# A change to a kernel

A Trainium2 kernel in raw Bass. Each change is traced through the code before it is run; then its result is given, and at the end why.

## The inputs

From the reference program:

~~~python
D_MODEL = 1024
BATCH = 1
SEQ = 512
DEPTH = 2
NORM_EPS = 1e-6
D_FF = 2816
D_MIX = D_MODEL
MLA_HEADS = 8
MLA_NOPE_DIM = 64
MLA_ROPE_DIM = 32
MLA_V_DIM = 64
MLA_QK_DIM = MLA_NOPE_DIM + MLA_ROPE_DIM
MLA_Q_RANK = 256
MLA_KV_RANK = 128
MLA_WIDTH = MLA_HEADS * MLA_V_DIM
ROPE_THETA = 10000.0
Q_BLOCK = 128
CONV_WIDTH = D_MIX // 4
CONV_KERNEL = 31
HY_WIDTH = D_MIX - MLA_WIDTH - CONV_WIDTH
HY_ORDER = 2
HY_SHORT_KERNEL = 3
HY_EMB_DIM = 33
HY_FILTER_DIM = 64
HY_FAST_DECAY_PCT = 0.3
HY_SLOW_DECAY_PCT = 1.5
HY_DECAY_TARGET = 1e-2
HY_FILTER_OUT = HY_ORDER * 2 * HY_WIDTH
IN_MLA_Q = MLA_Q_RANK
IN_MLA_KV = MLA_KV_RANK
IN_MLA_KPE = MLA_ROPE_DIM
IN_CONV = 2 * CONV_WIDTH
IN_HY = (HY_ORDER + 1) * HY_WIDTH
OFF_Q = 0
OFF_KV = OFF_Q + IN_MLA_Q
OFF_KPE = OFF_KV + IN_MLA_KV
OFF_CONV = OFF_KPE + IN_MLA_KPE
OFF_HY = OFF_CONV + IN_CONV
IN_COLS = OFF_HY + IN_HY
DEPTH_2 = 1
MEM_LEN = 256
HEAD_DIM = 64
NSA_HEADS = 16
NSA_KV_GROUPS = 4
CMP_LEN = 32
CMP_STRIDE = 16
def setup_inputs(seed=0):
    out = dict(first_inputs(seed))
    for name, value in second_inputs(seed + 1).items():
        if name != "x":
            out[name + "_2"] = value
    return out
def setup_inputs(seed=0):
    import zlib
    import numpy as np
    out = dict(_drawn_inputs(seed))
    spreads = {}
    factors = {'conv_ln_b': 2.895,
     'hy_filt_freq': 5.54,
     'g_mix_2': 3.128,
     'cmp_pos_k_2': 64.0,
     'cmp_pos_v_2': 64.0,
     'b_rg_a_2': 33.855,
     'b_rg_i_2': 8.0,
     'g_mem_2': 8.0,
     'g_mlp_2': 10.204,
     'g_final_2': 8.065,
     'conv_b_2': 3.632}
    for name, (base, spread) in spreads.items():
        noise = np.random.default_rng([zlib.crc32(name.encode()), seed]).standard_normal(out[name].shape)
        drawn = base * np.exp(spread * noise) if base else spread * noise
        out[name] = __import__('jax').numpy.asarray(drawn.astype(out[name].dtype))
    for name, factor in factors.items():
        out[name] = (out[name] * factor).astype(out[name].dtype)
    return out
~~~

## The kernel

This version passes the check below. Parts that the changes do not touch are left out, as marked.

~~~python
import itertools
import math
from contextlib import ExitStack
import numpy as np
import concourse.bass as bass
from concourse import mybir
F32 = mybir.dt.float32
F32R = mybir.dt.float32r
I32 = mybir.dt.int32
ALU = mybir.AluOpType
ACT = mybir.ActivationFunctionType
AX = mybir.AxisListType
P = 128
T = 512
TB = T // P
# ... lines 16 to 26 left out
HYC = 256
# ... lines 28 to 31 left out
HD = 64
# ... lines 33 to 55 left out
    at, places = 0, {}
    for layer in range(DEPTH):
# ... lines 58 to 61 left out
        places[name] = at
        at += n
    return places, at
def stream():
    first = {8: 0, 10: 0, 12: 0}
# ... lines 67 to 71 left out
        for part in parts:
            add(8, per * part)
            add(part, 8)
    for _ in range(DEPTH):
# ... lines 76 to 81 left out
    at = {}
    for name, count in BLOCKS2:
        at[name] = first[8]
# ... lines 85 to 96 left out
    before = FIRST[s - 1] if s else 0
# ... lines 98 to 100 left out
class Walk:
    def __init__(self):
        self.n = self.m = self.aux = self.sq = self.norm = self.full = self.split = 0
        self.tables = self.hid = self.rope = self.unit = self.part = self.item = self.vec = self.act = self.loads = self.sums = self.gate = 0
# ... lines 105 to 108 left out
    def small(self):
        self.aux += 1
        self.m += 1
        return self.aux - 1, self.m - 1
    def bank(self):
        self.m += 1
        return self.m - 1
def at_turn(base, per, i):
    return base if i is None else i * per + base
def build(nc, d):
    places, ncols = column_places()
    plan, _ = stream()
    ctx = ExitStack()
    with ctx:
# ... lines 123 to 125 left out
        K1 = 1024
        KB2 = T * 4
        X_AT, U_AT, RING_AT = 0, 16 * K1, 48 * K1
        H_AT = 96 * K1
        TMP_AT = 144 * K1
        ROPE_AT = 166 * K1
        SMALL_AT = 170 * K1
# ... lines 133 to 144 left out
        sg = [place(f"sg{i}", [P, T], F32, TMP_AT + (7 + i) * KB2) for i in range(2)]
# ... lines 146 to 148 left out
        cols = place("cols", [P, ncols], F32, SMALL_AT)
        at = SMALL_AT + (ncols * 4 + 31) // 32 * 32
        ident = place("ident", [P, P], F32, at)
        ones = place("ones", [P, P], F32, at + 512)
# ... lines 153 to 158 stand in the diff
        R_AT = 175 * K1
        def mid(name, shape, at, dt=F32):
            return place(name, shape, dt, at)
        hm_q = mid("hm_q", [P, 4, T], R_AT)
# ... lines 163 to 165 left out
        hy = mid("hy", [P, 6, T], R_AT + 16 * K1)
        y_conv = mid("y_conv", [P, 2, T], R_AT + 28 * K1)
        PADW = T + TAPS - 1
        conv_pad = mid("conv_pad", [P, 2, PADW], H_AT + 19 * K1)
        f_w1 = mid("f_w1", [EMB, HYF], H_AT)
        f_w23 = mid("f_w23", [HYF, 2, HYF], H_AT + 256)
        f_w4 = mid("f_w4", [HYF, 1024], H_AT + 1 * K1)
        f_z = mid("f_z", [EMB, T], H_AT + 5 * K1)
        f_h = [mid(f"f_h{i}", [HYF, T], H_AT + (7 + 2 * i) * K1) for i in range(2)]
# ... lines 175 to 190 stand in the diff
        v_all = mid("v_all", [P, TB, T], H_AT + 38 * K1)
        kpe_r = mid("kpe_r", [P, T], H_AT + 46 * K1)
        w_qb = mid("w_qb", [P, 2, HEADS * QK], R_AT + 8 * K1)
        w_kvb = mid("w_kvb", [P, 2, T], R_AT + 16 * K1)
        pt = [mid(f"pt{i}", [P, 1, TB, P], U_AT + 2 * i * K1) for i in range(4)]
        y2 = mid("y2", [P, KC, T], R_AT)
        gm0 = mid("gm0", [P, 2, T], R_AT + 16 * K1)
        w_ra = mid("w_ra", [P, 2, KC, P], H_AT)
        xc = [mid(f"xc{i}", [P, T], H_AT + (8 + 2 * i) * K1) for i in range(2)]
        kx = mid("kx", [P, 2, MEM], H_AT + 12 * K1)
# ... lines 201 to 234 left out
        psum = ctx.enter_context(nc.psum_tensor("psum", [P, 8 * T], F32))
        banks = [psum[:, T * i:T * i + T] for i in range(8)]
        ring = banks[0:4]
        score = [psum[:, T * i:T * i + 2 * T].rearrange("p (b n) -> p b n", b=2) for i in (4, 2)]
# ... lines 239 to 251 left out
        aux_done = sem("aux_done")
        taken = [sem(f"taken{i}") for i in range(4)]
# ... lines 254 to 264 left out
        dve_link = sem("dve_link")
        vec_ready = sem("vec_ready")
# ... lines 267 to 269 left out
        s_max = sem("s_max")
        exp_done = sem("exp_done")
        p_norm = sem("p_norm")
        t_full = sem("t_full")
# ... lines 274 to 298 left out
        tables_in = sem("tables_in")
        out_ready = sem("out_ready")
        pool_tick = sem("pool_tick")
        act_tick = sem("act_tick")
        out_written = sem("out_written")
        block = ctx.enter_context(nc.Block())
# ... lines 305 to 310 stand in the diff
            hi = w_hi[n % SPLIT][:, 0:k * P].rearrange("p (k n) -> p k n", n=P)
            lo = w_lo[n % SPLIT][:, 0:k * P].rearrange("p (k n) -> p k n", n=P)
            return hi, lo
        SINES = (5, 7, 9)
        ORDER = range(TB)
        KEEP = [full[0], full[1], full[2], sg[0]]
        def unit(**kw):
            kw["rows"] = slice(HD * (kw["head"] % 2), HD * (kw["head"] % 2) + HD)
# ... lines 319 to 327 left out
        def nsa_units():
            out = []
            for hp in range(0, HEADS2, 2):
                g = hp // (HEADS2 // GROUPS)
                for i in ORDER:
                    n = P * (i + 1)
                    for h in (hp, hp + 1):
                        r = slice(HD * (h % 2), HD * (h % 2) + HD)
                        q = q2[r, h // 2, P * i:P * i + P]
                        out.append(unit(head=h, i=i, kind="pair", scale=HD ** -0.5, n=n, keep=prob2, pt=None,
# ... lines 338 to 340 left out
                                        gate=gates[:, i, 3 * h + 1:3 * h + 3]))
            return out
        def parts_of(units, s):
            return sum(len(u["v"]) for u in units[0:max(s, 0)])
        TURN, VALUES = 3, 4
        @block.sync
        def _(sp):
# ... lines 348 to 375 left out
        def _(pool):
            n = 0
            for k, first, count in plan:
                def split(j, i=None):
# ... lines 380 to 393 left out
                    for q in range(PIECES):
                        part = slice(q * size, q * size + size)
                        ins = pool.tensor_tensor(lo[:, part], raw[:, part], hi[:, part].bitcast(F32), ALU.subtract)
# ... lines 397 to 408 left out
        def _(pe):
            w = Walk()
            def open_bank(m, i=None):
                if i is not None or m >= 4:
                    pe.wait_ge(taken[m % 4], at_turn(m // 4, 1, i))
                return ring[m % 4]
# ... lines 415 to 430 left out
            def norm(tiles, size=T, split=True):
                m = w.bank()
                out = open_bank(m)
                for c in range(tiles):
                    pe.wait_ge(sq_ready, w.sq + 1)
                    pe.matmul(out[:, 0:size], ones[:, :], sq[w.sq % 2][:, 0:size], start=(c == 0),
                              stop=(c == tiles - 1)).then_inc(sq_used, 1)
                    w.sq += 1
                w.full += tiles
                w.norm += 1
                if split:
                    w.split += tiles
# ... lines 443 to 518 left out
            def pairs(units):
# ... lines 520 to 530 left out
                for s in range(steps + 2):
# ... lines 532 to 555 left out
                    def project(gap, gaps):
# ... lines 557 to 574 left out
                        at = end
# ... lines 576 to 615 left out
                    if last:
                        if first:
                            pe.wait_ge(o_taken, w.item)
                            g = last[0][0]["head"] // (HEADS2 // GROUPS)
                            pe.matmul(pair_out[:, :], v_cmp[:, g, :, :].rearrange("p e c -> p (e c)"),
                                      pt_c[:, :, :].rearrange("p c q -> p (c q)"), start=True, stop=False,
                                      skip_group_check=True)
                        pe.wait_ge(g_taken, turns)
                        for b in range(2):
                            for c in range(groups):
                                end = b == 1 and c == groups - 1
                                for e, (u, k) in enumerate(last):
                                    mm = pe.matmul(pair_out[u["rows"], P * u["i"]:P * u["i"] + P], u["v"][b][c],
                                                   pt2[:, (2 * e + b) * groups + c, :], start=False, stop=end,
                                                   skip_group_check=True)
# ... lines 631 to 637 left out
            def rope_product(raw, rows, cols_, m_raw):
# ... lines 639 to 642 left out
                pe.matmul(out[0:rows, 0:cols_], rot[0:rows, 0:rows], raw, start=True,
                          stop=True).then_inc(aux_done, 1)
                w.rope += 1
            def mixer(layer):
                norm_x()
                w.loads += 4
                for k in range(14):
                    of_u(u_arrives if k == 0 else None)
                    if k in SINES:
# ... lines 652 to 656 left out
                        else:
                            pe.wait_ge(act_ready, w.act + l)
                            lhs, rhs = f_w23[:, l - 1, :], f_h[(l - 1) % 2][:, :]
                        pe.matmul(open_bank(m)[0:HYF, :], lhs, rhs, start=True, stop=True).then_inc(aux_done, 1)
                w.act += 3
                w.vec += 3
                pe.wait_ge(act_ready, w.act)
# ... lines 664 to 704 stand in the diff
                w.vec += 16
                w.act += 2
                for o in range(2):
                    v0 = w.vec
                    if o == 1:
                        pe.wait_ge(vec_ready, v0)
                    jobs = []
                    for t in range(TB):
# ... lines 713 to 748 stand in the diff
                for t in range(TB):
                    a, m = w.small()
                    pe.matmul(open_bank(m)[:, :], kvn[:, 0, P * t:P * t + P], w_kvb[:, 1, :], start=True,
                              stop=True).then_inc(aux_done, 1)
                norm(2, split=False)
                for h in range(0, HEADS, 2):
                    a, m = w.small()
                    pe.matmul(open_bank(m)[:, :], w_kvb[:, 0, NOPE * h:NOPE * h + P], kvn[:, 0, :],
                              start=True, stop=True).then_inc(aux_done, 1)
# ... lines 758 to 827 left out
            for k in range(2):
# ... lines 829 to 832 left out
                for tc in range(2):
                    for c in range(KC):
                        for q, (a_, b_) in enumerate(((mem_hi, hi), (mem_lo, hi), (mem_hi, lo))):
                            mm = pe.matmul(out[:, P * tc:P * tc + P], a_[:, c, P * tc:P * tc + P], b_[:, c, :],
                                           start=(c == 0 and q == 0), stop=(c == KC - 1 and q == 2),
                                           skip_group_check=True)
# ... lines 839 to 959 left out
        def _(act):
# ... lines 961 to 963 left out
            def take(dst, src, m, func=ACT.Copy, **kw):
                return act.activation(dst, src, func, **kw).then_inc(taken[m % 4], 1)
# ... lines 966 to 973 left out
            def norm(srcs, dim, ready, highs=None, size=T, between=None):
                for c, s in enumerate(srcs):
                    ready(c)
                    if w.sq >= 2:
                        act.wait_ge(sq_used, w.sq - 1)
                    act.activation(sq[w.sq % 2][:, 0:size], s, ACT.Square).then_inc(sq_ready, 1)
                    w.sq += 1
                if between is not None:
                    between()
                m = w.bank()
                act.wait_ge(sq_used, w.sq)
                if w.norm:
                    act.wait_ge(rinv_ready, w.norm)
                take(std[:, 0:size], ring[m % 4][:, 0:size], m, ACT.Sqrt, scale=1.0 / dim, bias=col("eps", None, 0))
                w.norm += 1
                if highs is None:
                    w.full += len(srcs)
                else:
                    for dst in highs:
                        to_high(dst)
# ... lines 994 to 1048 left out
                    if per == 1:
                        w.act += part
                    w.n += 8
                    w.m += 8
# ... lines 1053 to 1067 stand in the diff
                        if k >= 4:
                            act.wait_ge(pv_done, k - 3)
                        for b in range(len(u["v"])):
                            act.wait_ge(t_full, p + b + 1)
                            nch, rows = len(u["chunks"]), u["chunks"][0][1]
# ... lines 1073 to 1078 stand in the diff
            def pairs(units):
                u0, p0, i0 = w.unit, w.part, w.item
                steps = len(units) // 2
                marks, m_out = {}, None
                turns = turns_before = 0
                for s in range(steps + 2):
# ... lines 1085 to 1114 left out
                    for e in range(2):
# ... lines 1116 to 1121 left out
                        if e == 0 and s < steps and units[2 * s]["i"] == 0:
                            act.wait_ge(c_less, units[2 * s]["head"] // 2 + 1)
                            act.activation(prob_c[:, :], prob_c[:, :], ACT.Exp, scale=HD ** -0.5).then_inc(c_exp, 1)
                        if s < steps:
                            u, k = units[2 * s + e], u0 + 2 * s + e
                            j, n_ = k % 8, u["n"]
                            keep, sc = u["keep"][k % 4], score[e]
                            act.wait_ge(s_max, k + 1)
                            if s >= 2:
                                act.wait_ge(g_turned, turns_before)
                            act.activation(e0[:, j, 0:1], nb[:, j, 1:2], ACT.Exp).then_inc(act_tick, 1)
                            for b in range(2):
                                act.activation(keep[b][:, 0:n_], sc[:, b, 0:n_], ACT.Exp, bias=nb[:, j, b:b + 1],
                                               scale=u["scale"], accum_out=sums[:, j, b:b + 1])\
                                   .then_inc(exp_done, 1)
                    turns_before = turns
                w.unit += len(units)
                w.part += parts_of(units, len(units))
                w.item += sum(u["closes"] for u in units)
            def small_done(a):
                act.wait_ge(aux_done, a + 1)
            def mixer(layer):
                norm_x(x_updated)
                if layer == 0:
                    act.wait_ge(vec_ready, w.vec + 1)
                    act.activation(sinq[0:QK, :], f_a[0:QK, :], ACT.Sin).then_inc(act_ready, 1)
                    act.wait_ge(vec_ready, w.vec + 2)
                    act.activation(cosq[0:QK, :], f_n[0:QK, :], ACT.Sin).then_inc(act_ready, 1)
                    w.vec += 2
                    w.act += 2
                small_load(f_w1[:, :], d["f_w1"][layer])
# ... lines 1153 to 1161 stand in the diff
                    if 2 <= k < 4:
                        done(n)
                        take(g_sig[:, k - 2, :], ring[m % 4][:, :], m, ACT.Sigmoid)
                    elif 4 <= k < 8:
                        done(n)
                        take(hm_q[:, k - 4, :], ring[m % 4][:, :], m)
                        latents.append(m)
                    if k in SINES:
                        l = SINES.index(k)
                        w.small()
                        act.wait_ge(vec_ready, w.vec + l + 1)
                        act.activation(f_h[l % 2][:, :], f_a[0:HYF, :], ACT.Sin).then_inc(act_ready, 1)
                w.vec += 3
                w.act += 3
                places_ = [w.small()[1] for _ in range(8)]
                for t in range(TB):
                    for o in range(2):
                        wait_taken(act, places_[2 * t + o])
                        if t:
                            act.wait_ge(sq_used, w.sq - 1)
                        act.activation(f_abs[o][:, :],
# ... lines 1183 to 1193 stand in the diff
                    w.small()
                    w.small()
                    if j == 0:
                        w.small()
                    elif j == 1:
                        norm([y_conv[:, t, :] for t in range(2)], CONVC,
                             lambda t: act.wait_ge(vec_ready, v0 + 1 + t))
                        w.full -= 2
                        for t in range(2):
                            act.wait_ge(vec_ready, v0 + 3 + t)
                            act.activation(y_conv[:, t, :], y_conv[:, t, :], ACT.Silu,
                                           bias=col("ln_b", layer, t)).then_inc(act_ready, 1)
                        w.act += 2
                    elif j == 2:
                        norm([hm_q[:, 0, :], hm_q[:, 1, :]], QRANK, lambda c: wait_taken(act, latents[c]))
                    else:
                        norm([hm_q[:, 2, :]], KVRANK, lambda c: wait_taken(act, latents[2]))
                w.vec += 16
                for o in range(2):
                    if o == 1:
                        act.wait_ge(vec_ready, w.vec)
                        small_load(w_kvb[:, :, :], d["w_kvb"][layer])
                    for t in range(TB):
                        a, m = w.small()
                        small_done(a)
                        take(v_tok[:, t, :], ring[m % 4][:, 0:HYC], m)
                    w.aux += TB
                    w.m += TB
                    if o == 0:
# ... lines 1223 to 1229 stand in the diff
                    act.activation(sq[w.sq % 2][:, :], hy[:, 4 + c, :], ACT.Square).then_inc(sq_ready, 1)
                    w.sq += 1
                for t in range(TB):
                    a, m = w.small()
                    small_done(a)
                    take(v_all[:, t, :], ring[m % 4][:, :], m)
                norm([], HYC, None)
# ... lines 1237 to 1279 left out
            u0 = w.full
# ... lines 1281 to 1289 left out
            v0 = w.vec
# ... lines 1291 to 1445 left out
        def _(dve):
            w = Walk()
            links = [0]
            def step(ins):
                links[0] += 1
                ins.then_inc(dve_link, 1)
                return links[0]
            def link(ins):
                dve.wait_ge(dve_link, step(ins))
            def done(n, i=None):
                dve.wait_ge(gemm_done, at_turn(n + 1, 4, i))
            def small_done(a):
                dve.wait_ge(aux_done, a + 1)
            def arrived(ins):
                w.vec += 1
                return ins.then_inc(vec_ready, 1)
            def norm(srcs, gains, outs=None, lows=None, highs=None, size=T, signal=None, gathered=False):
                m = w.bank()
                if not gathered:
                    w.sq += len(srcs)
                wait_taken(dve, m)
                if w.full:
                    dve.wait_ge(u_full, w.full)
                if w.hid:
                    dve.wait_ge(hid_full, w.hid)
                dve.reciprocal(rinv[:, 0:size], std[:, 0:size]).then_inc(rinv_ready, 1)
                w.norm += 1
                dve.wait_ge(rinv_ready, w.norm)
                count = len(srcs)
                for c in range(count + 1):
                    if c < count:
                        if outs is not None:
                            out = outs[c]
                        else:
                            out = full[(w.split + c) % 3][:, 0:size]
                            if w.split + c >= 3:
                                dve.wait_ge(u_ready, w.split + c - 2)
                        dve.scalar_tensor_tensor(out, srcs[c], gains(c), rinv[:, 0:size], ALU.mult,
                                                 ALU.mult).then_inc(signal or u_full, 1)
                    if c >= 1 and outs is None:
                        dve.wait_ge(u_hi_ready, w.split + c)
                        dve.tensor_tensor(lows[c - 1], full[(w.split + c - 1) % 3][:, 0:size],
                                          highs[c - 1].bitcast(F32), ALU.subtract).then_inc(u_ready, 1)
                w.full += count
                if outs is None:
                    w.split += count
# ... lines 1492 to 1649 left out
                        dve.tensor_scalar(nb[:, j, 0:1], mx[:, j, 0:1], -u["scale"], None, ALU.mult)\
# ... lines 1651 to 1667 left out
            def pairs(units, take_tile):
# ... lines 1669 to 1674 left out
                for s in range(steps + 2):
# ... lines 1676 to 1700 left out
                        dve.scalar_tensor_tensor(nb[:, j, 0:2], mx[:, j, 0:2], -u["scale"],
                                                 floors[:, 2 * u["i"]:2 * u["i"] + 2], ALU.mult, ALU.min)\
# ... lines 1703 to 1726 left out
                    if opening:
# ... lines 1728 to 1732 left out
                        gate = gates[:, :, 6 * hp:6 * hp + 6].rearrange("p t (e k) -> p t e k", k=3)[:, :, :, 0]
# ... lines 1734 to 1736 left out
                    for e in range(2 if s < steps else 0):
# ... lines 1738 to 1743 left out
                        for b in range(2):
                            keep = u["keep"][k % 4][b][:, 0:n]
                            dve.tensor_scalar(keep, keep, ri[:, j, b:b + 1], u["gate"][:, b:b + 1], ALU.mult,
                                              ALU.mult).then_inc(p_norm, 1)
                w.unit += len(units)
                w.part += parts_of(units, len(units))
            def mixer(layer):
                def c(name, k, rows=P):
                    return col(name, layer, k, rows)
# ... lines 1753 to 1765 left out
                def convolve(count):
                    for tap in range(taps[0], taps[0] + count):
                        for t in range(2):
# ... lines 1769 to 1774 left out
                            else:
                                ins = dve.scalar_tensor_tensor(acc, src, c("conv_w", TAPS * t + tap), acc,
# ... lines 1777 to 1782 left out
                for k in range(14):
# ... lines 1784 to 1798 left out
                    else:
# ... lines 1800 to 1805 left out
                        dve.scalar_tensor_tensor(hy[:, h, 0:T - 1], src[:, 1:T], c("short_w", 3 * h + 2),
                                                 hy[:, h, 0:T - 1], ALU.mult, ALU.add).then_inc(taken[m % 4], 1)
                        convolve(2)
                    if k in SINES:
                        l = SINES.index(k)
                        a, m = w.small()
                        small_done(a)
# ... lines 1813 to 1815 left out
                        dve.tensor_scalar(arg, ring[m % 4][0:HYF, :], c("fb", l, HYF), c("freq", 0, HYF),
                                          ALU.add, ALU.mult).then_inc(taken[m % 4], 1)
                        wait_taken(dve, m)
# ... lines 1819 to 1826 stand in the diff
                        small_done(a)
                        dve.tensor_tensor(filt[:, o, t, :, :].rearrange("p b c -> p (b c)"), ring[m % 4][:, :],
                                          decay[:, t, :], ALU.mult).then_inc(taken[m % 4], 1)
                    for m_ in (m - 1, m):
                        wait_taken(dve, m_)
                    step(dve.tensor_tensor(fsum[:, t, :, :], filt[:, :, t, 0, :], filt[:, :, t, 1, :], ALU.add))
                    dve.tensor_tensor(fdif[:, t, :, :], filt[:, :, t, 0, :], filt[:, :, t, 1, :], ALU.subtract)\
                       .then_inc(vec_ready, 2 if t < TB - 1 else 3)
# ... lines 1835 to 1858 stand in the diff
                            arrived(dve.scalar_tensor_tensor(y_conv[:, t, :], ring[m % 4][:, :], -1.0 / CONVC,
# ... lines 1860 to 1866 stand in the diff
                        dve.wait_ge(u_full, w.full)
                        dve.reciprocal(rinv[:, :], std[:, :]).then_inc(rinv_ready, 1)
                        w.norm += 1
                        dve.wait_ge(rinv_ready, w.norm)
                        for t in range(2):
# ... lines 1872 to 1881 stand in the diff
                dve.wait_ge(dve_link, links[0])
                w.vec += 1
                dve.sem_inc(vec_ready, 1)
# ... lines 1885 to 1905 stand in the diff
                    dve.wait_ge(vec_ready, w.vec)
                    dve.wait_ge(dve_link, links[0])
# ... lines 1908 to 1919 stand in the diff
                norm([hy[:, 4 + k, :] for k in range(2)], lambda k: c("g_out", 6 + k),
                     outs=[hy[:, 4 + k, :] for k in range(2)])
                w.aux += HEADS // 2
                w.m += HEADS // 2
                cos, sin = cosq[0:QK, :], sinq[0:QK, :]
                rotate(hm_q[0:QK, 3, :], [(kpe_r[0:QK, :], 0)], cos, sin, QK, T, None)
# ... lines 1926 to 1976 left out
            n0, m0, v0 = w.n, w.m, w.vec
# ... lines 1978 to 1991 left out
            for t in range(KC):
# ... lines 1993 to 2014 left out
                if t in (4, 5):
                    for c in range(4 * (t - 4), 4 * (t - 4) + 4):
                        ins = dve.scalar_tensor_tensor(mem_t[:, c, :], mem_t[:, c, :], col("g_mem", None, c),
# ... lines 2018 to 2143 left out
    cc, sc = tables(np.arange(NCMP) * 16 + 31, HD)
# ... lines 2145 to 2171 left out
        gate, up, down = (a[f"{name}_w_{x}"][i] for x in ("gate", "up", "down"))
        first = 0
        for part in PARTS:
# ... lines 2175 to 2201 left out
    first = 0
    for part in PARTS2:
# ... lines 2204 to 2209 left out
    cols = []
# ... lines 2211 to 2263 left out
~~~

## The check

Each version is built for the chip and then run in the instruction-level simulator with its race detector on. The run must end, and the outputs must be finite and agree with the reference within bounds. A version can fail by a data race, a semaphore race, a deadlock, NaN or inf, wrong values, a read of memory that it has not written, or a refusal by the build. The simulator fills memory that was never written with NaN and refuses most reads of bytes that still belong to an earlier tile. The race detector takes semaphore waits and drains, with what follows from them, as order. Queue order serves between TensorE's matmuls and transposes, except in the row-tile case below; on another engine it does not order a compute instruction's write after an earlier compute instruction's read, whatever the distance. It also counts as data races, when nothing orders them, two engines on one PSUM bank and 32-partition quadrant, reads included; two matmuls from different row tiles of one tiling mode into one bank and quadrant; and two Pool instructions in which different Q7 cores both read or both write the same 16 partitions, the cores being counted from each operand's start partition. A wait on an engine's compute instruction covers its earlier compute instructions. Most reads of SBUF or PSUM bytes last written under another tensor's name are refused, padding included.

## Change 1, to the kernel above

~~~diff
--- before.py
+++ after.py
@@ -153,6 +153,7 @@
         rot = place("rot", [P, P], F32, at + 1024)
         mx, nb, sums, e0, ri = (place(name, [P, 8, 8], F32, at + 1536 + 256 * k)
                                 for k, name in enumerate(("mx", "nb", "sums", "e0", "ri")))
+        weighed, inverse = mx[:, 0, :], nb[:, 0, :]
         mxc, sumc, ric, floors = (place(name, [P, 8], F32, at + 1536 + 5 * 256 + 32 * k)
                                   for k, name in enumerate(("mxc", "sumc", "ric", "floors")))
         assert at + 1536 + 5 * 256 + 4 * 32 <= 175 * K1
@@ -175,16 +176,18 @@
         f_n = mid("f_n", [P, T], H_AT + 11 * K1)
         f_a = mid("f_a", [P, T], H_AT + 13 * K1)
         f_abs = [mid(f"f_abs{i}", [P, T], H_AT + (15 + 2 * i) * K1) for i in range(2)]
-        spec = mid("spec", [P, 2, 4, 3, HYC], H_AT)
-        dft = mid("dft", [P, 2, TB, T], H_AT + 24 * K1)
+        spec = mid("spec", [P, 2, 2, 2, 2, HYC], H_AT)
+        dft = mid("dft", [P, 2, 2, 2, T // 2], H_AT + 24 * K1)
         decay = mid("decay", [P, TB, T], H_AT + 40 * K1)
         filt = mid("filt", [P, 2, TB, 2, HYC], U_AT)
         fsum = mid("fsum", [P, TB, 2, HYC], U_AT + 16 * K1)
         fdif = mid("fdif", [P, TB, 2, HYC], U_AT + 24 * K1)
-        idft = mid("idft", [P, 2, TB, T], U_AT)
+        idft = mid("idft", [P, 2, 2, T], U_AT)
+        v_pm = mid("v_pm", [P, 2, 2, HYC], U_AT + 8 * K1)
+        y_pm = mid("y_pm", [P, 2, 2, HYC], U_AT + 12 * K1)
         v_tok = mid("v_tok", [P, TB, HYC], U_AT + 16 * K1)
-        y_spec = mid("y_spec", [P, TB, 2, HYC], U_AT + 20 * K1)
-        prod = [mid(f"prod{i}", [P, 2, HYC], U_AT + (28 + 2 * i) * K1) for i in range(2)]
+        y_spec = mid("y_spec", [P, 2, 2, 2, HYC], U_AT + 20 * K1)
+        prod = mid("prod", [P, 2, 2, HYC], U_AT + 28 * K1)
         qn, kvn = hm_q[:, 0:2, :], hm_q[:, 2:3, :]
         q_all = mid("q_all", [P, HEADS, T], H_AT + 6 * K1)
         k_all = mid("k_all", [P, HEADS, T], H_AT + 22 * K1)
@@ -305,6 +308,10 @@
         def col(name, layer, k, rows=P):
             c = places[(name, layer) if layer is not None else name] + k
             return cols[0:rows, c:c + 1]
+        def parity(a):
+            return a.rearrange("p (q r) -> p r q", r=2)
+        def alternate(a, t):
+            return a.rearrange("p (j q r) -> p r j q", j=2, r=2)[:, t // 2, t % 2, :]
         def wait_taken(eng, m, i=None):
             eng.wait_ge(taken[m % 4], at_turn(m // 4 + 1, 1, i))
         def weights(n, k):
@@ -664,41 +671,45 @@
                 for t in range(TB):
                     for o in range(2):
                         a, m = w.small()
-                        pe.matmul(open_bank(m)[:, :], f_h[0][:, P * t:P * t + P],
+                        pe.matmul(open_bank(m)[:, :], alternate(f_h[0][:, :], t),
                                   f_w4[:, T * o:T * o + T], start=True, stop=True).then_inc(aux_done, 1)
-                outs = [open_bank(w.bank()) for _ in range(2)]
+                out = open_bank(w.bank())
                 for t in range(TB):
                     for o in range(2):
                         pe.wait_ge(sq_ready, w.sq + 1)
-                        for b in range(2):
-                            mm = pe.matmul(outs[o][:, 0:HYC], ones[:, :],
-                                           f_abs[o][:, HYC * b:HYC * b + HYC],
-                                           start=(t == 0 and b == 0), stop=(t == TB - 1 and b == 1))
+                        for c in range(2):
+                            for b in range(2):
+                                at = HYC * b + P * c
+                                mm = pe.matmul(out[:, 2 * o + c:2 * o + c + 1], f_abs[o][:, at:at + P], ones[:, 0:1],
+                                               start=(t == 0 and b == 0), stop=(t == TB - 1 and b == 1),
+                                               skip_group_check=True)
                         mm.then_inc(sq_used, 1)
                         w.sq += 1
-                w.tables += 3
+                w.tables += 7
                 pe.wait_ge(tables_in, 16 * (w.tables - 1))
                 pe.wait_ge(vec_ready, w.vec + 9)
-                for j in range(TB):
-                    for part, src in ((0, fsum), (1, fdif)):
+                for k in range(4):
+                    j, part = divmod(k, 2)
+                    src = (fsum, fdif)[part]
+                    for r in range(2):
                         a, m = w.small()
                         out = open_bank(m)
-                        for t in range(TB):
-                            mm = pe.matmul(out[:, :], dft[:, part, t, P * j:P * j + P],
-                                           src[:, t, :, :].rearrange("p o c -> p (o c)"),
-                                           start=(t == 0), stop=(t == TB - 1))
+                        for i in range(2):
+                            mm = pe.matmul(out[:, :], dft[:, r, part, i, P * j:P * j + P],
+                                           src[:, 2 * r + i, :, :].rearrange("p o c -> p (o c)"),
+                                           start=(i == 0), stop=(i == 1))
                         mm.then_inc(aux_done, 1)
-                    if j == 0:
+                    if k == 0:
                         pe.wait_ge(vec_ready, w.vec + 11)
                         a, m = w.small()
                         out = open_bank(m)
                         for t in range(2):
                             mm = pe.matmul(out[:, :], ones[:, :], y_conv[:, t, :], start=(t == 0), stop=(t == 1))
                         mm.then_inc(aux_done, 1)
-                    elif j == 1:
+                    elif k == 1:
                         norm(2, split=False)
                         w.full -= 2
-                    elif j == 2:
+                    elif k == 2:
                         norm(2, split=False)
                     else:
                         norm(1, split=False)
@@ -713,36 +724,37 @@
                         a, m = w.small()
                         out = open_bank(m)
                         for c in range(2):
-                            mm = pe.transpose(out[:, P * c:P * c + P], hy[:, 2 * o + c, P * t:P * t + P],
+                            mm = pe.transpose(out[:, P * c:P * c + P], alternate(hy[:, 2 * o + c, :], t),
                                               ident[:, :])
                         mm.then_inc(aux_done, 1)
                         jobs.append(m)
                     for m in jobs:
                         wait_taken(pe, m)
-                    for j in range(TB):
-                        a, m = w.small()
-                        out = open_bank(m)
-                        for part in range(2):
-                            for t in range(TB):
-                                mm = pe.matmul(out[:, HYC * part:HYC * part + HYC],
-                                               dft[:, part, t, P * j:P * j + P], v_tok[:, t, :],
-                                               start=(t == 0), stop=(t == TB - 1), skip_group_check=True)
-                        mm.then_inc(aux_done, 1)
+                    for j in range(2):
+                        for r in range(2):
+                            a, m = w.small()
+                            out = open_bank(m)
+                            for part in range(2):
+                                for i in range(2):
+                                    mm = pe.matmul(out[:, HYC * part:HYC * part + HYC],
+                                                   dft[:, r, part, i, P * j:P * j + P], v_tok[:, 2 * r + i, :],
+                                                   start=(i == 0), stop=(i == 1), skip_group_check=True)
+                            mm.then_inc(aux_done, 1)
                     if o == 0:
                         norm(2, split=False)
                         pe.wait_ge(tables_in, 16 * w.tables)
-                    for c in range(2):
-                        a, m = w.small()
-                        out = open_bank(m)
-                        for j in range(TB):
-                            if c == 0:
-                                pe.wait_ge(vec_ready, v0 + j + 1)
-                            for part in range(2):
-                                mm = pe.matmul(out[:, :], y_spec[:, j, part, P * c:P * c + P],
-                                               idft[:, part, j, :], start=(j == 0 and part == 0),
-                                               stop=(j == TB - 1 and part == 1))
-                        mm.then_inc(aux_done, 1)
-                    w.vec += TB + 2
+                    outs = [open_bank(w.small()[1]) for _ in range(2)]
+                    for j in range(2):
+                        pe.wait_ge(vec_ready, v0 + j + 1)
+                        for c in range(2):
+                            for r in range(2):
+                                for part in range(2):
+                                    mm = pe.matmul(outs[c][:, HYC * r:HYC * r + HYC], y_spec[:, j, r, part, P * c:P * c + P],
+                                                   parity(idft[:, part, j, :])[:, r, :], start=(j == 0 and part == 0),
+                                                   stop=(j == 1 and part == 1), skip_group_check=True)
+                            if j == 1:
+                                mm.then_inc(aux_done, 1)
+                    w.vec += 2 + 2
                 w.loads += 2
                 pe.wait_ge(small_in, 16 * w.loads)
                 pe.wait_ge(u_full, w.full)
@@ -1053,15 +1065,6 @@
             def attention(units):
                 u0, p0 = w.unit, w.part
                 for s in range(len(units) + TURN):
-                    if s < len(units):
-                        u, k = units[s], u0 + s
-                        n, j = u["n"], k % 8
-                        keep, sc = u["keep"][k % 4], score[s % 2]
-                        act.wait_ge(s_max, k + 1)
-                        if s >= 4:
-                            act.wait_ge(t_full, p0 + parts_of(units, s - 3))
-                        act.activation(keep[:, 0:n], sc[:, 0, 0:n], ACT.Exp, bias=nb[:, j, 0:1],
-                                       scale=u["scale"], accum_out=sums[:, j, 0:1]).then_inc(exp_done, 1)
                     if s >= TURN:
                         u, k = units[s - TURN], u0 + s - TURN
                         p = p0 + parts_of(units, s - TURN)
@@ -1073,6 +1076,15 @@
                             act.activation(u["pt"][k % 4][0:rows, b, 0:nch, :],
                                            turned[(p + b) % 2][0:rows, 0:P * nch]
                                            .rearrange("p (c q) -> p c q", q=P), ACT.Copy).then_inc(t_taken, 1)
+                    if s < len(units):
+                        u, k = units[s], u0 + s
+                        n, j = u["n"], k % 8
+                        keep, sc = u["keep"][k % 4], score[s % 2]
+                        act.wait_ge(s_max, k + 1)
+                        if s >= 4:
+                            act.wait_ge(t_full, p0 + parts_of(units, s - 3))
+                        act.activation(keep[:, 0:n], sc[:, 0, 0:n], ACT.Exp, bias=nb[:, j, 0:1],
+                                       scale=u["scale"], accum_out=sums[:, j, 0:1]).then_inc(exp_done, 1)
                 w.unit += len(units)
                 w.part += parts_of(units, len(units))
                 w.item += sum(u["closes"] for u in units)
@@ -1153,9 +1165,16 @@
                 small_load(f_w23[:, :, :], d["f_w23"][layer])
                 small_load(f_w4[:, :], d["f_w4"][layer])
                 small_load(f_z[:, :], d["f_z"])
-                act.dma_start(decay[:, :, :], d["decay"]).then_inc(tables_in, 16)
-                act.dma_start(dft[:, :, :, :], d["dft"]).then_inc(tables_in, 16)
-                w.tables += 3
+                for h in range(2):
+                    act.dma_start(decay[HD * h:HD * h + HD, :, :].rearrange("p (r j) f -> p r j f", r=2),
+                                  d["decay"].rearrange("(q r) (j h) f -> h q r j f", r=2, h=2)[h])\
+                       .then_inc(tables_in, 16)
+                for h in range(2):
+                    for r in range(2):
+                        act.dma_start(dft[HD * h:HD * h + HD, r, :, :, :],
+                                      d["dft"].rearrange("(q r) a (j h) f -> h r q a j f", r=2, h=2)[h, r, :, :, :, 0:T // 2])\
+                           .then_inc(tables_in, 16)
+                w.tables += 7
                 latents = []
                 for k in range(14):
                     n, m = w.gemm()
@@ -1183,11 +1202,10 @@
                                        filt[:, o, t, :, :].rearrange("p b c -> p (b c)"), ACT.Abs)\
                            .then_inc(sq_ready, 1)
                         w.sq += 1
-                for _ in range(2):
-                    w.bank()
+                w.bank()
                 act.wait_ge(sq_used, w.sq)
                 act.wait_ge(vec_ready, w.vec + 9)
-                act.dma_start(idft[:, :, :, :], d["idft"]).then_inc(tables_in, 16)
+                act.dma_start(idft[:, :, :, :], d["idft"][:, :, 0:2, :]).then_inc(tables_in, 16)
                 small_load(w_qb[:, :, :], d["w_qb"][layer])
                 v0 = w.vec + 11
                 for j in range(TB):
@@ -1223,7 +1241,7 @@
                         norm([y_conv[:, t, :] for t in range(2)], CONVC, lambda t: act.wait_ge(act_ready, w.act))
                     w.aux += 2
                     w.m += 2
-                    w.vec += TB + 2
+                    w.vec += 2 + 2
                 for c in range(2):
                     act.wait_ge(vec_ready, w.vec)
                     act.wait_ge(sq_used, w.sq - 1)
@@ -1819,8 +1837,8 @@
                         reduce_angle(arg, n_)
                         arrived(clamp_angle(arg))
                 w.act += 3
-                dve.wait_ge(tables_in, 16 * (w.tables + 2))
-                w.tables += 3
+                dve.wait_ge(tables_in, 16 * (w.tables + 6))
+                w.tables += 7
                 for t in range(TB):
                     for o in range(2):
                         a, m = w.small()
@@ -1835,24 +1853,23 @@
                     convolve(1)
                 w.vec += 9
                 convolve(TAPS - taps[0])
-                sums_at = [w.bank() for _ in range(2)]
+                m = w.bank()
                 w.sq += 2 * TB
-                rk = sg[0][:, :].rearrange("p (o c) -> p o c", o=2)
                 dve.wait_ge(sq_used, w.sq)
-                for o, m in enumerate(sums_at):
-                    dve.reciprocal(rk[:, o, :], ring[m % 4][:, 0:HYC]).then_inc(taken[m % 4], 1)
-                for m in sums_at:
-                    wait_taken(dve, m)
-                for j in range(TB):
-                    for part in range(2):
-                        a, m = w.small()
-                        small_done(a)
-                        src = ring[m % 4][:, :].rearrange("p (o c) -> p o c", o=2)
-                        if part == 0:
-                            step(dve.tensor_tensor(spec[:, :, j, 2, :], src, rk, ALU.mult))
-                        dve.tensor_tensor(spec[:, :, j, part, :], src, rk, ALU.mult).then_inc(taken[m % 4], 1)
+                link(dve.tensor_tensor(weighed[:, 0:4], ring[m % 4][:, 0:4],
+                                       cols[:, places["hy_d", layer]:places["hy_d", layer] + 4], ALU.mult))
+                dve.reciprocal(inverse[:, 0:4], ring[m % 4][:, 0:4]).then_inc(taken[m % 4], 1)
+                wait_taken(dve, m)
+                for k in range(4):
+                    j, part = divmod(k, 2)
+                    a, m_even = w.small()
+                    a, m = w.small()
+                    small_done(a)
+                    even, odd = (ring[m_ % 4][:, :].rearrange("p (o c) -> p o c", o=2) for m_ in (m_even, m))
+                    dve.tensor_tensor(spec[:, :, j, 0, part, :], even, odd, ALU.add).then_inc(taken[m_even % 4], 1)
+                    dve.tensor_tensor(spec[:, :, j, 1, part, :], even, odd, ALU.subtract).then_inc(taken[m % 4], 1)
                     m_spec = m
-                    if j == 0:
+                    if k == 0:
                         a, m = w.small()
                         small_done(a)
                         for t in range(2):
@@ -1860,7 +1877,7 @@
                                                              y_conv[:, t, :], ALU.mult, ALU.add))
                         dve.wait_ge(vec_ready, w.vec)
                         dve.sem_inc(taken[m % 4], 1)
-                    elif j == 1:
+                    elif k == 1:
                         m = w.bank()
                         w.sq += 2
                         wait_taken(dve, m)
@@ -1872,10 +1889,10 @@
                             arrived(dve.scalar_tensor_tensor(y_conv[:, t, :], y_conv[:, t, :], c("ln_g", t),
                                                              rinv[:, :], ALU.mult, ALU.mult))
                         w.act += 2
-                    elif j == 2:
+                    elif k == 2:
                         dve.wait_ge(vec_ready, w.vec)
-                        norm([hm_q[:, k, :] for k in range(2)], lambda k: c("g_q", k),
-                             outs=[qn[:, k, :] for k in range(2)])
+                        norm([hm_q[:, t, :] for t in range(2)], lambda t: c("g_q", t),
+                             outs=[qn[:, t, :] for t in range(2)])
                     else:
                         norm([hm_q[:, 2, :]], lambda k: c("g_kv", 0), outs=[kvn[:, 0, :]])
                 wait_taken(dve, m_spec)
@@ -1885,21 +1902,28 @@
                 for o in range(2):
                     w.aux += TB
                     w.m += TB
-                    for j in range(TB):
+                    for j in range(2):
+                        a, m_even = w.small()
                         a, m = w.small()
                         small_done(a)
-                        src = ring[m % 4][:, :].rearrange("p (h c) -> p h c", h=2)
+                        even, odd = (ring[m_ % 4][:, :].rearrange("p (h c) -> p h c", h=2) for m_ in (m_even, m))
                         if j:
                             dve.wait_ge(vec_ready, w.vec)
-                        step(dve.tensor_tensor(prod[0][:, :, :], src, spec[:, o, j, 0:2, :], ALU.mult))
-                        dve.tensor_tensor(prod[1][:, :, :], src, spec[:, o, j, 1:3, :], ALU.mult)\
-                           .then_inc(taken[m % 4], 1)
-                        dve.wait_ge(dve_link, links[0])
-                        step(dve.tensor_tensor(y_spec[:, j, 0, :], prod[0][:, 0, :], prod[0][:, 1, :],
-                                               ALU.subtract))
+                        dve.tensor_tensor(v_pm[:, 0, :, :], even, odd, ALU.add).then_inc(taken[m_even % 4], 1)
+                        dve.tensor_tensor(v_pm[:, 1, :, :], even, odd, ALU.subtract).then_inc(taken[m % 4], 1)
+                        wait_taken(dve, m_even)
                         wait_taken(dve, m)
-                        arrived(dve.tensor_tensor(y_spec[:, j, 1, :], prod[1][:, 0, :], prod[1][:, 1, :],
-                                                  ALU.add))
+                        k_ = spec[:, o, j, :, :, :]
+                        step(dve.tensor_tensor(prod[:, :, :, :].rearrange("p s h c -> p s (h c)"),
+                                               v_pm[:, :, :, :].rearrange("p s h c -> p s (h c)"),
+                                               k_.rearrange("p s h c -> p s (h c)"), ALU.mult))
+                        step(dve.tensor_tensor(y_pm[:, :, 1, :], v_pm[:, :, 0, :], k_[:, :, 1, :], ALU.mult))
+                        link(dve.tensor_tensor(y_pm[:, :, 0, :], v_pm[:, :, 1, :], k_[:, :, 0, :], ALU.mult))
+                        link(dve.tensor_tensor(y_pm[:, :, 1, :], y_pm[:, :, 1, :], y_pm[:, :, 0, :], ALU.add))
+                        link(dve.tensor_tensor(y_pm[:, :, 0, :], prod[:, :, 0, :], prod[:, :, 1, :], ALU.subtract))
+                        step(dve.tensor_tensor(y_spec[:, j, 0, :, :], y_pm[:, 0, :, :], y_pm[:, 1, :, :], ALU.add))
+                        arrived(dve.tensor_tensor(y_spec[:, j, 1, :, :], y_pm[:, 0, :, :], y_pm[:, 1, :, :],
+                                                  ALU.subtract))
                     if o == 0:
                         norm([y_conv[:, k, :] for k in range(2)], lambda k: c("g_out", 4 + k),
                              outs=[y_conv[:, k, :] for k in range(2)])
@@ -1908,12 +1932,14 @@
                     for ch in range(2):
                         a, m = w.small()
                         small_done(a)
-                        tmp = prod[ch][:, :, :].rearrange("p h c -> p (h c)")
-                        dve.scalar_tensor_tensor(tmp, hy[:, 2 * o + ch, :], c("hy_d", 2 * o + ch),
-                                                 ring[m % 4][:, :], ALU.mult, ALU.add).then_inc(taken[m % 4], 1)
+                        tmp = prod[:, ch, :, :]
+                        at = 2 * o + ch
+                        dve.scalar_tensor_tensor(tmp, parity(hy[:, at, :]), weighed[:, at:at + 1],
+                                                 ring[m % 4][:, :].rearrange("p (r q) -> p r q", r=2), ALU.mult,
+                                                 ALU.add).then_inc(taken[m % 4], 1)
                         wait_taken(dve, m)
-                        arrived(dve.tensor_tensor(hy[:, 2 * o + 2 + ch, :], tmp, hy[:, 2 * o + 2 + ch, :],
-                                                  ALU.mult))
+                        gate = parity(hy[:, at + 2, :])
+                        arrived(dve.scalar_tensor_tensor(gate, tmp, inverse[:, at:at + 1], gate, ALU.mult, ALU.mult))
                 w.loads += 2
                 w.aux += TB
                 w.m += TB
~~~

### Trace

1. Hunks in order.
- `weighed, inverse`: views of `mx[:, 0, :]` and `nb[:, 0, :]`.
- New shapes for `spec`, `dft`, `idft`, `y_spec`, `prod`; new `v_pm`, `y_pm` in the U area.
- `parity`, `alternate`: strided views.
- PE: stationary `alternate(f_h[0])`; one bank for four column sums; `w.tables += 7`; spectrum loop over `k`, `r`.
- PE: strided transposes; forward DFT over `j`, `r`; inverse into two banks `outs`; `w.vec += 2 + 2`.
- ACT `attention`: the Exp block moves after the Copy block.
- ACT: `decay` in 2 DMAs, `dft` in 4; one `w.bank()`; `idft` sliced; `w.vec`.
- DVE: `tables_in` counts; `weighed`, `inverse`; `spec` from `even`, `odd`; `v_pm`, `prod`, `y_pm`, `y_spec`; final gating.

2. Space. `spec`: 16 × 256 × 4 = 16384 bytes from H_AT, below `dft` at 24K. `dft`: 8 × 256 × 4 = 8192, ending at 32K, below `decay` at 40K. In U: `idft` 4 × 512 × 4 = 8192 (0 to 8K), `v_pm` 8 to 12K, `y_pm` 12 to 16K, `v_tok` 16 to 20K, `y_spec` 8192 (20 to 28K), `prod` 4096 (28 to 32K), ending at RING_AT. Nothing overlaps among these.

3. `tables_in`. Layer 0 issues 2 + 4 = 6 DMAs, then `idft`: 7. DVE waits `16 * (0 + 6)` = 96; PE waits `16 * (7 - 1)` = 96, later 112. `idft` is issued only after `act.wait_ge(vec_ready, w.vec + 9)`, which follows the DVE wait, so 96 on DVE means exactly the six. PE's wait for 96 follows the sum matmuls, and ACT issues `idft` after `sq_used`, so the seventh DMA can be in flight then; but PE next waits `vec_ready, w.vec + 9`, which carries the DVE wait. The data is ordered; whether the detector objects to that wait is left as a possible semaphore race. Layer 1 uses 208 and 224.

4. DMA shapes. Destination `decay` half: [64, 2, 2, 512]; source `h q r j f` indexed by `[h]`: [q, 2, j, f]. The declarations in `d` are left out. With 128 rows and 4 blocks, q = 64 and j = 2 fit. Partition 64h + q, slot (r, j) gets time 128(2j + h) + 2q + r = 256j + 2p + r, which is what `alternate` selects for t = 2r + j. The partition step stays in dim 0.

5. Column sums on PE. `out[:, 2*o+c : +1]`, stationary [128, 128] fp32, moving `ones[:, 0:1]`. At t = 0, o = 0: c = 0, b = 0 has `start=True` (column 0 written), b = 1 adds; c = 1, b = 0 has `start=True` again. The Trainium skill, "PSUM — Partial Sum Buffer", states that a starting matmul clears the written-bits of the whole bank on its quadrants and that the next non-starting matmul overwrites where the bit is clear. Four starts fall in t = 0, on columns 0, 1, 2, 3 in turn. After the last, only column 3 has its bit. At t = 1, b = 0, columns 0, 1, 2 overwrite: the t = 0 quarter of those sums is lost. The result is finite and nonzero; `weighed × inverse` cancels for the skip term, but the convolution term is scaled too large. Wrong values are certain if the run gets that far.

6. Inverse DFT. `start=(j == 0 and part == 0)` into `outs[c]`: j = 0, r = 0 starts columns 0:256 and part 1 adds; r = 1 starts columns 256:512 and clears the bits of columns 0:256. At j = 1, r = 0, part 0 overwrites, so the j = 0 frequencies vanish from even times. A second wrong-value fault. The forward DFT differs: each `part` group (i = 0, 1) finishes before the next start, so its data survives.

7. DVE operand legality. `even, odd = (ring[m_ % 4]...)`, and `ring = banks[0:4]` are slices of `psum`. `dve.tensor_tensor(spec[...], even, odd, ALU.add)` therefore takes two tensor inputs from PSUM. The same page of the Trainium skill states that a VectorE instruction may take at most one tensor input from PSUM, and that with two the chip reads the second as zeros without error. The removed lines paired `src` (PSUM) with `rk` or `spec` (SBUF), one PSUM input each. Four new lines break the rule: two into `spec`, two into `v_pm`. This is an operand combination the hardware rules do not allow, visible statically in the instruction. The `weighed` line and the `scalar_tensor_tensor` into `tmp` have one PSUM input each, their other inputs in SBUF, and are legal.

8. Release of `m_even`. The add increments `taken[m_even % 4]`, and the subtract after it still reads `even`. PE's `open_bank` for `m_even + 4` waits only on `taken[m_even % 4]`. Spectrum loop, offsets from the first bank: k = 0 uses 0, 1, extra 2; k = 1 uses 3, 4, norm 5. Bank number 4 reuses the slot of 0, and PE opens it after the add alone. Between, PE waits `vec_ready, w.vec + 11`, met by two increments after the nine; the lines that raise them are in `convolve`, which precedes the subtract, and are partly left out. So nothing printed orders the matmul into 4 after the subtract of k = 0: a PSUM write against a read, a data race in the run. In the `o` loop, `outs` open the slots of the j = 0 banks; `outs[1]` waits on the j = 0 subtract before any matmul is issued, which covers that case.

9. `v_pm`, `y_pm`, `prod` on DVE. At j = 1, `dve.wait_ge(vec_ready, w.vec)` covers the last `arrived` and all earlier reads. `wait_taken` on both banks orders the reads of `v_pm`; each `link` orders the `y_pm` chain, and the first covers the two `step`s. At o = 1, j = 0, `wait_taken` in the `ch` loop and the completions waited for afterwards cover `prod`: the last `arrived` reads `prod[:, 1]`, and `wait_taken(dve, m)` on the later subtract covers it. This chain holds.

10. Counts. Banks: sums 1 on all three engines; spectrum 8 plus extras; `o` loop 4 + 4 + 2, and one more for the norm at o = 0, with ACT's `w.m += TB` and `+= 2` matching. `vec_ready` per `o`: 2 + 2 `arrived`, as PE and ACT add; PE waits `v0 + 1`, `v0 + 2` match j = 0, 1. Both `outs` release through DVE j = 0 and j = 1 work that needs only issued matmuls, so no cycle forms there.

11. `attention` reorder. Step s now does the Copy of unit s − 3 first, waiting `t_full`, before Exp of unit s. The PE side is left out, so a cycle cannot be tested. `weighed` and `inverse` are written under `mx` and `nb` before their reads; later attention writes depend on lines left out.

12. Ranking. The two-PSUM-input instructions of step 7 exist in every build and are met before any instruction runs; the race of step 8 needs the run, and the faults of steps 5 and 6 show only in the outputs. The forecast is a refusal at build, with the PSUM race as the next candidate should the build accept those operands.

Verdict before the run: the build refuses it (chance of passing: 2 in 100).

### Result

The version was refused by the build.

~~~text
AssertionError: tensor_tensor: in0 and in1 cannot both be in PSUM; an instruction reads at most one non-scalar input from PSUM (copy one to SBUF first)
  line 2286, in kernel: build(nc, d)
  line 1463, in build: @block.vector
  line 1980, in _: mixer(layer)
  line 1869, in mixer: dve.tensor_tensor(spec[:, :, j, 0, part, :], even, odd, ALU.add).then_inc(taken[m_even % 4], 1)
~~~

## Trying a fix

Step 7 found it: line 1869 hands `tensor_tensor` the PSUM views `even` and `odd` as in0 and in1, as do three sibling lines. One view needs an SBUF copy, which also ends step 8's early release. Steps 5 and 6 name separate start-flag faults, mended too.

~~~diff
--- before.py
+++ after.py
@@ -682,5 +682,6 @@
                                 at = HYC * b + P * c
                                 mm = pe.matmul(out[:, 2 * o + c:2 * o + c + 1], f_abs[o][:, at:at + P], ones[:, 0:1],
-                                               start=(t == 0 and b == 0), stop=(t == TB - 1 and b == 1),
+                                               start=(t == 0 and o == 0 and c == 0 and b == 0),
+                                               stop=(t == TB - 1 and b == 1),
                                                skip_group_check=True)
                         mm.then_inc(sq_used, 1)
@@ -751,5 +752,6 @@
                                 for part in range(2):
                                     mm = pe.matmul(outs[c][:, HYC * r:HYC * r + HYC], y_spec[:, j, r, part, P * c:P * c + P],
-                                                   parity(idft[:, part, j, :])[:, r, :], start=(j == 0 and part == 0),
+                                                   parity(idft[:, part, j, :])[:, r, :],
+                                                   start=(j == 0 and r == 0 and part == 0),
                                                    stop=(j == 1 and part == 1), skip_group_check=True)
                             if j == 1:
@@ -1867,6 +1869,9 @@
                     small_done(a)
                     even, odd = (ring[m_ % 4][:, :].rearrange("p (o c) -> p o c", o=2) for m_ in (m_even, m))
-                    dve.tensor_tensor(spec[:, :, j, 0, part, :], even, odd, ALU.add).then_inc(taken[m_even % 4], 1)
-                    dve.tensor_tensor(spec[:, :, j, 1, part, :], even, odd, ALU.subtract).then_inc(taken[m % 4], 1)
+                    held = sg[0][:, :].rearrange("p (o c) -> p o c", o=2)
+                    dve.tensor_copy(held, even).then_inc(taken[m_even % 4], 1)
+                    wait_taken(dve, m_even)
+                    dve.tensor_tensor(spec[:, :, j, 0, part, :], held, odd, ALU.add)
+                    dve.tensor_tensor(spec[:, :, j, 1, part, :], held, odd, ALU.subtract).then_inc(taken[m % 4], 1)
                     m_spec = m
                     if k == 0:
@@ -1910,7 +1915,9 @@
                         if j:
                             dve.wait_ge(vec_ready, w.vec)
-                        dve.tensor_tensor(v_pm[:, 0, :, :], even, odd, ALU.add).then_inc(taken[m_even % 4], 1)
-                        dve.tensor_tensor(v_pm[:, 1, :, :], even, odd, ALU.subtract).then_inc(taken[m % 4], 1)
+                        held = prod[:, 0, :, :]
+                        dve.tensor_copy(held, even).then_inc(taken[m_even % 4], 1)
                         wait_taken(dve, m_even)
+                        dve.tensor_tensor(v_pm[:, 0, :, :], held, odd, ALU.add)
+                        dve.tensor_tensor(v_pm[:, 1, :, :], held, odd, ALU.subtract).then_inc(taken[m % 4], 1)
                         wait_taken(dve, m)
                         k_ = spec[:, o, j, :, :, :]
~~~

Each sum and difference now reads one PSUM view and one SBUF copy. The copy raises `taken` for the even bank once, the subtract for the odd bank, so counts hold. `sg[0]` is free where `rk` lived; `prod[:, 0]` is rewritten only after `wait_taken`. One start per bank keeps the other columns' partial sums. The risk left is in the strided DMAs, the reuse of `mx` and `nb`, and the reordered `attention`, whose partner lines are left out. Chance of passing: 74 in 100.

The patched version passed the check.

The pass confirms that no `tensor_tensor` is left with two PSUM inputs; the patched version was not run on a chip. The patch cures the fault and keeps the change, at the price of one copy per pair and, in the spectrum loop, one added wait; in the `o` loop the wait on the even bank was there before and only moves. The start-flag hunks were not tested alone.

## Why change 1 failed

The rule that decides the case is the limit of one PSUM tensor input per VectorE instruction, set by the build's check and by the Trainium skill, "PSUM — Partial Sum Buffer". Before the change these lines were protected because they paired one PSUM `src` with `rk` or `spec` in SBUF. No program results from the refused build, so nothing reaches a chip.

The trace in hindsight. Step 7 decided it. Step 8 says "nothing printed orders the matmul into 4 after the subtract of k = 0". That holds: PE opens bank 2 after `pe.wait_ge(vec_ready, w.vec + 11)`, then banks 3 and 4, and the two `arrived` that follow the subtract are the 12th and 13th (ACT waits for them as `v0 + 1 + t` with `v0 = w.vec + 11`), so the 10th and 11th come before the subtract.

The last sentence of step 8 is false for o = 0: `norm(2, split=False)` takes the slot of the j = 0 even bank, so `outs` take the slots of the j = 0 odd and j = 1 even banks, and `outs[1]` waits only on the j = 1 add while the subtract still reads that bank. The early release (not run) is gone in the patched version, where the copy is the even bank's only reader and the subtract is the odd bank's last.

The faults of steps 5 and 6 were not run: the first build was refused, and the patched version carries their repair. Steps 4 and 11 rested on left-out lines. The patch touches neither the DMAs, nor the `tables_in` waits, nor `attention`, so the pass settles step 3's semaphore doubt, step 4's shapes and step 11's reorder for the check.

To carry over. When a change gives a VectorE instruction two tensor inputs, follow each input view back to its tensor: at most one may lie in PSUM, pointer scalars not counted. If both do, one needs a copy to SBUF first. A bank's release belongs no earlier than its last reader: on it, on a later compute instruction of that engine, or behind a wait on it or a drain.
